# A change to a kernel

A Trainium2 kernel in Tile for eight cores. Each change is traced through the code before it is run; then its result is given, and at the end why.

## The inputs

From the reference program:

~~~python
D_MODEL = 2048
BATCH = 1
SEQ = 512
DEPTH = 1
PLE_DIM = 256
SG_HEADS = 4
SG_HEAD_DIM = 128
SG_WIDTH = SG_HEADS * SG_HEAD_DIM
SG_CHUNK = 128
SC_GROUPS = 4
SC_GROUP_DIM = 128
SC_WIDTH = SC_GROUPS * SC_GROUP_DIM
SC_KERNEL = 3
GDN_HEADS = 8
GDN_HEAD_DIM = 128
GDN_WIDTH = GDN_HEADS * GDN_HEAD_DIM
GDN_CONV = 4
GDN_CHUNK = 64
MIX_WIDTH = SG_WIDTH + SC_WIDTH + GDN_WIDTH
D_FF = 4 * D_MODEL
EPS = 1e-6
IN_SIZES = (2 * SG_WIDTH, 3 * SC_WIDTH, 3 * GDN_WIDTH, GDN_WIDTH, GDN_HEADS, GDN_HEADS)
IN_COLS = int(sum(IN_SIZES))
IN_SPLITS = [int(s) for s in np.cumsum(IN_SIZES)[:-1]]
kernel_name = "hybrid_sgu_shortconv_gdn_block"
_first_inputs = setup_float32
_narrow_inputs = setup_float32
~~~

## The kernel

This version passes the check below. Parts that the changes do not touch are left out, as marked.

~~~python
import math
from collections import deque
import numpy as np
import ml_dtypes
from concourse import mybir, bass
BF = mybir.dt.bfloat16
F32 = mybir.dt.float32
OP = mybir.AluOpType
AF = mybir.ActivationFunctionType
G8 = [list(range(8))]
ALL = ("core_a", "core_b", "hbm")
PAIR = ("core_a", "core_b")
EPS = 1e-6
def input_shard_spec():
    return {
        "p": (None, None, ALL, None),
        "sg_ln_g": (None, PAIR),
        "sg_ln_b": (None, PAIR),
        "sg_w": (None, PAIR, None, None),
        "sg_b": (None, PAIR, None),
        "sc_conv": (None, None, PAIR),
        "gdn_a_log": (None, ALL),
        "gdn_dt_bias": (None, ALL),
        "out_norm_a": (None, PAIR),
        "out_norm_b": (None, PAIR),
        "w_o": (None, None, ALL),
        "norm_ffn": (None, ALL),
        "w_ff1": (None, None, ALL),
        "w_ff2": (None, ALL, None),
    }
R_SC, R_GN, R_OA, R_OB, R_SB, R_NF, R_PLE, R_B = 0, 3, 4, 5, 6, 7, 9, 25
def constants():
    i = np.arange(128)
    I, J = i[:, None], i[None, :]
    c = {}
    c["ident"] = (I == J).astype(np.float32)
    c["ident2"] = c["ident"]
    for s in range(7):
        c["m%d" % s] = ((I >> (s + 1) == J >> (s + 1)) & ((I >> s) & 1 == 1) & ((J >> s) & 1 == 0)).astype(np.float32)
    c["tril"] = (J <= I).astype(np.float32)
    c["triu"] = (I <= J).astype(np.float32)
    c["pair"] = (I % 64 == J % 64).astype(np.float32)
    c["up"] = np.where(J > I, 1e30, 0).astype(np.float32)
    names = list(c)
    return names, np.stack([c[n] for n in names], 1).astype(ml_dtypes.bfloat16)
def kernel(tc, ins, outs):
    nc = tc.nc
    out = outs[0]
    PE, DV, AC, PO, SP = nc.tensor, nc.vector, nc.scalar, nc.gpsimd, nc.sync
    pid = SP.partition_id()
    pidv = DV.partition_id()
    pidp = PO.partition_id()
    pida = AC.partition_id()
    with tc.sbuf_pool(name="big", bufs=1) as big, tc.sbuf_pool(name="sb", bufs=1) as sb, tc.psum_pool(name="ps", bufs=1) as pp:
        BANKS = {"A": (0, 2), "B": (2, 4), "C": (6, 2)}
        def bank(name, tag, dt=F32):
            first, n = BANKS[tag]
            return pp.tile([128, 512 if dt == F32 else 1024], dt, name=name, tag=tag, bufs=n, offset=first * 2048)
        def one_bank(name, i):
            return pp.tile([128, 512], F32, name=name, offset=i * 2048)
        def st(shape, dt, name, **kw):
            return sb.tile(shape, dt, name=name, **kw)
        def at(off, shape, name, dt=BF, **kw):
            return big.tile(shape, dt, name=name, offset=off, **kw)
        def after(waiter, earlier):
            tc.add_manual_dep(waiter.ins, earlier.ins.name, mybir.DependencyInfo(mybir.DependencyClass.Sync, mybir.DependencyReason.DATA), reason="paced load")
        onesb = st([128, 128], BF, "onesb")
        DV.memset(onesb[:], 1.0)
        onec = st([128, 1], F32, "onec")
        DV.memset(onec[:], 1.0)
# ... lines 71 to 78 left out
        dumb = bank("dumb", "A")
        def keep_busy(n):
            for _ in range(n):
                PE.matmul(dumb[:], lhsT=dum[:, 0:128], rhs=dum[:], start=True, stop=True)
        with tc.manual_schedule(engines={mybir.EngineType.PE, mybir.EngineType.Activation, mybir.EngineType.DVE, mybir.EngineType.Pool}):
# ... lines 84 to 95 left out
            C = {n: cbt[:, j - 2, :] for j, n in enumerate(cn) if j >= 2}
# ... lines 97 to 99 left out
            def wload(off, col, n, name, dyn):
                t = at(off, [128, 16, n], name)
                SP.dma_start(out=t[:], in_=wbig[:, :, bass.ds(col + dyn * n, n)])
                return t
            w_ab = st([128, 16, 16], BF, "w_ab")
            SP.dma_start(out=w_ab[:], in_=wbig[:, :, 6656:6672])
            wk = at(32896, [128, 16, 128], "wk")
            for hf in range(2):
                SP.dma_start(out=wk[:, hf * 8:hf * 8 + 8, :], in_=wbig[:, hf * 8:hf * 8 + 8, bass.ds(3584 + pid * 128, 128)])
            SP.dma_start(out=cbt[:], in_=cbd[:, 2:, :])
            SP.dma_start(out=prmG[:], in_=ins["gdn_conv"][0].rearrange("j (s h c) -> j s h c", s=3, h=8)[:, :, bass.ds(pid, 1), :].rearrange("j s o c -> j s (o c)"))
            wv = wload(32896 + 8192, 4608, 128, "wv", pid)
            wq = wload(32896 + 4096, 2560, 128, "wq", pid)
# ... lines 113 to 115 left out
            for j in range(2):
                SP.dma_start(out=wsg[:, :, j, :], in_=wbig[:, :, bass.ds(512 * j + hp * 128, 128)])
            wsc = at(65792, [128, 16, 3, 128], "wsc")
            for j in (1, 2, 0):
                SP.dma_start(out=wsc[:, :, j, :], in_=wbig[:, :, bass.ds(1024 + 512 * j + hp * 128, 128)])
            xown = st([128, 4, 256], BF, "xown")
            SP.dma_start(out=xown[:], in_=ins["x"][0].rearrange("(t p) c -> p t c", p=128)[:, :, bass.ds(pid * 256, 256)])
            wo = at(78080, [128, 16, 256], "wo")
            SP.dma_start(out=wo[:], in_=ins["w_o"][0].rearrange("(k p) c -> p k c", p=128))
            wf1 = [at(86272 + 8192 * i, [128, 16, 256], "wf1_%d" % i) for i in range(4)]
            def load_ff1(i):
                return SP.dma_start(out=wf1[i][:], in_=ins["w_ff1"][0].rearrange("(k p) c -> p k c", p=128)[:, :, i * 256:(i + 1) * 256])
            load_ff1(0)
            load_ff1(1)
            nfb = st([128, 2, 512], BF, "nfb")
            for hf in range(2):
                SP.dma_start(out=nfb[hf * 64:hf * 64 + 64, :, :], in_=ins["norm_final"][:].rearrange("(b h c) -> h b c", b=2, h=2)[hf].partition_broadcast(64))
            dtb = st([128, 2], BF, "dtb")
            PO.dma_start(out=dtb[:, 0:1], in_=ins["gdn_dt_bias"][:, :].partition_broadcast(128).rearrange("p a b -> p (a b)"))
            PO.dma_start(out=dtb[:, 1:2], in_=ins["gdn_a_log"][:, :].partition_broadcast(128).rearrange("p a b -> p (a b)"))
            prmB = st([R_B, 128], BF, "prmB")
            PO.dma_start(out=prmB[R_SC:R_SC + 3, :], in_=ins["sc_conv"][0])
            PO.dma_start(out=prmB[R_GN:R_GN + 1, :], in_=ins["gdn_norm"][:, :])
            PO.dma_start(out=prmB[R_OA:R_OA + 1, :], in_=ins["out_norm_a"][:, :])
            PO.dma_start(out=prmB[R_OB:R_OB + 1, :], in_=ins["out_norm_b"][:, :])
            PO.dma_start(out=prmB[R_SB:R_SB + 1, :], in_=ins["sg_b"][0])
            PO.dma_start(out=prmB[R_NF:R_NF + 2, :], in_=ins["norm_ffn"][0].rearrange("(r c) -> r c", c=128))
            PO.dma_start(out=prmB[R_PLE:R_PLE + 16, :], in_=ins["norm_ple"][0].rearrange("(r c) -> r c", c=128))
            ones32 = st([128, 128], F32, "ones32")
            DV.memset(ones32[:], 1.0)
# ... lines 146 to 149 left out
            eal = st([128, 1], F32, "eal")
            AC.activation(out=eal[:], in_=dtb[:, 1:2], func=AF.Exp)
            def rsq(o, i):
                PO.tensor_tensor(out=o, in0=i, in1=mhalf[:, 0:o.shape[-1]], op=OP.pow)
            def param_cols(prm, n, name, tag="A"):
                b = bank(name + "b", tag, BF)
                PE.transpose(b[:, 0:n], prm[:], ident[0:n, 0:n])
                t = st([128, n], F32, name)
                DV.tensor_copy(out=t[:], in_=b[:, 0:n])
                return t
            pcA = param_cols(prmA, 16, "pcA")
            sqx = at(139520, [128, 16, 512], "sqx")
# ... lines 162 to 164 left out
            for i in range(4):
                for j in range(4):
                    k = 4 * i + j
                    src = xT[i][:, j, :]
                    if j == 1 or j == 3:
                        AC.activation(out=sqx[:, k, :], in_=src, func=AF.Square)
                    else:
                        (DV if j == 0 else PO).tensor_tensor(out=sqx[:, k, :], in0=src, in1=src, op=OP.mult)
                    DV.tensor_scalar(out=xnT[:, k, 2:514], in0=src, scalar1=pcA[:, k:k + 1], scalar2=None, op0=OP.mult)
                for j in (0, 1, 3, 2):
                    for t in range(4):
                        PE.matmul(ssb[:, t:t + 1], lhsT=sqx[:, 4 * i + j, t * 128:(t + 1) * 128], rhs=onesb[:, 0:1], start=False, stop=(i == 3 and j == 2 and t == 3))
                keep_busy(4 if i < 3 else 1)
            ab = bank("ab", "C")
            def ab_mm(i):
                for k in range(16):
                    PE.matmul(ab[:, i * 16:i * 16 + 16], lhsT=xnT[:, k, 2 + i * 128:2 + i * 128 + 128], rhs=w_ab[:, k, :], start=(k == 0), stop=(k == 15))
            for i in range(4):
                ab_mm(i)
            sst = st([128, 4], F32, "sst")
            DV.tensor_scalar(out=sst[:], in0=ssb[:, 0:4], scalar1=1.0 / 2048, scalar2=EPS, op0=OP.mult, op1=OP.add)
            rx = st([128, 4], F32, "rx")
            rsq(rx[:], sst[:])
            sgw_raw = st([128, 128], BF, "sgw_raw")
            PO.dma_start(out=sgw_raw[:], in_=ins["sg_w"][0, 0])
            lnb = st([128, 2, 128], BF, "lnb")
            PO.dma_start(out=lnb[:, 0, :], in_=ins["sg_ln_g"][:, :].partition_broadcast(128).rearrange("p a b -> p (a b)"))
            PO.dma_start(out=lnb[:, 1, :], in_=ins["sg_ln_b"][:, :].partition_broadcast(128).rearrange("p a b -> p (a b)"))
            pt = st([64, 256], BF, "pt")
            PO.dma_start(out=pt[:], in_=ins["p"][0, 0])
            xh = at(57472, [128, 16, 258], "xh")
            tha = (pida % 2) * 256
            th_ = (pidp % 2) * 256
            def xh_copy(q):
                AC.copy(out=xh[:, q * 4:q * 4 + 4, :], in_=xnT[:, q * 4:q * 4 + 4, bass.ds(tha, 258)])
            xh_copy(0)
            xh_copy(1)
            def rows_diag(r, n):
                dd = at(147712, [128, 4, 128], "rsd", tag="rsd", bufs=2)
                for c in range(n):
                    DV.tensor_scalar(out=dd[:, c, :], in0=ident, scalar1=r[:, c:c + 1], scalar2=None, op0=OP.mult)
                return dd
            def rows_mm(dd, n, name, tag):
                w = bank(name + "rw", tag)
                for c in range(n):
                    PE.matmul(w[:, c * 128:(c + 1) * 128], lhsT=onesb[:], rhs=dd[:, c, :], start=True, stop=True)
                return w
            def sum_cols(sq, n, name, tag):
                b = bank(name + "ss", tag)
                for c in range(n):
                    PE.matmul(b[:, c:c + 1], lhsT=sq[:, c * 128:(c + 1) * 128], rhs=onesb[:, 0:1], start=True, stop=True)
                return b[:, 0:n]
            dgc = st([128, 15, 128], BF, "dgc")
            rdx = rows_diag(rx, 4)
# ... lines 219 to 244 left out
            def need(key):
                while key not in V:
                    fill(0.01 - owed[0])
            def later(cost, f):
                todo.append((cost, f))
            V = {}
            def mm_job(name, n_mm, cost, mm, tag="A"):
                def step(i):
                    def f():
                        if i == 0:
                            V[name] = bank(name, tag)
                        mm(V[name], i)
                    return f
                return [(cost, step(i)) for i in range(n_mm)]
            def proj_job(w, name):
                return mm_job(name, 16, 0.263, lambda b, k: PE.matmul(b[:], lhsT=w[:, k, :], rhs=xnT[:, k, 2:514], start=(k == 0), stop=(k == 15)))
            def silu2(y, name):
                th = at(143616, [128, 512], "th", tag="th", bufs=2)
                AC.activation(out=th[:], in_=y, func=AF.Tanh, scale=0.5)
                o = st([128, 512], BF, name)
                DV.scalar_tensor_tensor(out=o[:], in0=th[:], scalar=1.0, in1=y, op0=OP.add, op1=OP.mult)
                return o
            def pre_(name):
                pre = st([128, 515], BF, "pre", tag="pre", bufs=2)
                DV.memset(pre[:, 0:3], 0.0)
                DV.tensor_tensor(out=pre[:, 3:515], in0=V[name + "p"][:], in1=rrow[:, 2:514], op=OP.mult)
                V[name + "pre"] = pre
            def cv_(s, name):
                pre = V[name + "pre"]
                cv = bank(name + "cv", "A")
                for j in range(4):
                    PE.matmul(cv[:], lhsT=dgc[:, 4 * s + j, :], rhs=pre[:, j:j + 512], start=(j == 0), stop=(j == 3))
                V[name + "2"] = silu2(cv[:], name + "2")
            def sq_(name):
                sq = at(145664, [128, 512], "sq", tag="sq", bufs=2)
                AC.activation(out=sq[:], in_=V[name + "2"][:], func=AF.Square)
                V[name + "sq"] = sq
            def tok(src, name, tag):
                b = bank(name, tag, BF)
                for c in range(4):
                    PE.transpose(b[:, c * 128:(c + 1) * 128], src[:, c * 128:(c + 1) * 128], ident)
                return b[:, 0:512].rearrange("p (c d) -> p c d", c=4)
            def bc(col):
                return col.unsqueeze(2).broadcast_to([128, 4, 128])
            CH = [slice(c * 128, (c + 1) * 128) for c in range(4)]
# ... lines 290 to 299 left out
            def vt_():
                vt = tok(V["v2"], "vt", "C")
                DV.tensor_tensor(out=vk[:, :, 0:128], in0=vt, in1=bc(V["hbr"][:]), op=OP.mult)
                V["vt"] = vt
            def q_ss():
                b = sum_cols(V["qsq"][:], 4, "q", "C")
                bq = st([128, 4], F32, "bq")
                DV.tensor_scalar(out=bq[:], in0=b, scalar1=4 * EPS, scalar2=128 * EPS, op0=OP.add, op1=OP.mult)
                V["bq"] = bq
# ... lines 309 to 323 left out
            def uv_mm(b, i):
                n, k = i // 16, i % 16
                PE.matmul(b[:, n * 256:(n + 1) * 256], lhsT=xh[:, k, 2 + n * 128:2 + n * 128 + 128], rhs=wsg[:, k, :, :].rearrange("p a b -> p (a b)"), start=(k == 0), stop=(k == 15))
# ... lines 327 to 348 left out
                    PO.tensor_scalar(out=dgc[:, 12 + j, :], in0=ident, scalar1=V["pcB"][:, R_SC + j:R_SC + j + 1], scalar2=None, op0=OP.mult)
# ... lines 350 to 360 left out
                DV.tensor_scalar(out=zg[:], in0=z2[:], scalar1=V["pcB"][:, R_GN:R_GN + 1], scalar2=0.5, op0=OP.mult, op1=OP.mult)
# ... lines 362 to 392 left out
            def sc_mm(j):
                lo, n = (2, 256) if j == 0 else (0, 258)
                return mm_job("scp%d" % j, 16, 0.134, lambda b, k: PE.matmul(b[:, 0:n], lhsT=wsc[:, k, j, :], rhs=xh[:, k, lo:258], start=(k == 0), stop=(k == 15)))
# ... lines 396 to 410 left out
                    DV.scalar_tensor_tensor(out=ya[:], in0=fb[:, n * 128:(n + 1) * 128], scalar=V["pcB"][:, R_SB:R_SB + 1], in1=V["g2"][:, n, 0, :], op0=OP.add, op1=OP.mult)
# ... lines 412 to 425 left out
            def yat_():
                b = bank("yaT", "C")
                for n in range(2):
                    PE.matmul(b[:, n * 128:(n + 1) * 128], lhsT=V["ya"][n][:], rhs=V["da"][n][:], start=True, stop=True)
                AC.activation(out=ysg[:], in_=b[:, 0:256], func=AF.Copy, scale=V["pcB"][:, R_OA:R_OA + 1])
            def sc1_():
                gcs_ = st([128, 258], BF, "gcs")
                DV.tensor_tensor(out=gcs_[:], in0=V["scp1"][:, 0:258], in1=V["rh2"][:], op=OP.mult)
                V["gcs"] = gcs_
            def sc2_():
                gm = st([128, 258], BF, "gm")
                DV.tensor_tensor(out=gm[:], in0=V["scp2"][:, 0:258], in1=V["gcs"][:], op=OP.mult)
                V["gm"] = gm
# ... lines 439 to 458 left out
            def y_ss():
                b = sum_cols(V["ybq"][:], 2, "y", "C")
                v = st([128, 2], F32, "yv")
                DV.tensor_scalar(out=v[:], in0=b, scalar1=1.0 / 128, scalar2=EPS, op0=OP.mult, op1=OP.add)
                rsq(v[:], v[:])
                V["ydd"] = rows_diag(v, 2)
            def y_out():
                w = rows_mm(V["ydd"], 2, "y", "C")
                DV.scalar_tensor_tensor(out=ysc[:], in0=V["yb"][:], scalar=V["pcB"][:, R_OB:R_OB + 1], in1=w[:, 0:256], op0=OP.mult, op1=OP.mult)
# ... lines 468 to 526 left out
            UT = [None, None]
            def mask(e, s):
                e.tensor_tensor(out=nM[s][:], in0=negA[:], in1=C["m%d" % s].unsqueeze(1).broadcast_to([128, 4, 128]), op=OP.mult)
# ... lines 530 to 548 left out
            def scal_a():
                DV.tensor_tensor(out=gd[:], in0=gcol[:, 4:8], in1=gcol[:, 0:4], op=OP.subtract)
                AC.activation(out=egc[:, 0:8], in_=gcol[:], func=AF.Exp)
                AC.activation(out=egc[:, 8:12], in_=gd[:], func=AF.Exp)
                AC.activation(out=erow[:], in_=grow[:], func=AF.Exp)
            def scal_b():
                DV.tensor_tensor(out=bex[:], in0=beta[:], in1=egc[:, 0:4], op=OP.mult)
                DV.tensor_tensor(out=bex[:], in0=bex[:], in1=kr2[:], op=OP.mult)
                DV.scalar_tensor_tensor(out=hbr[:], in0=beta[:], scalar=0.5, in1=kr[:], op0=OP.mult, op1=OP.mult)
                V["hbr"] = hbr
            def kt_():
                V["kt"] = tok(k2_, "kt", "C")
            def kbe_():
                DV.tensor_tensor(out=vk[:, :, 128:256], in0=V["kt"], in1=bc(bex[:]), op=OP.mult)
            def ktail_():
                DV.tensor_tensor(out=ktail[:], in0=V["kt"], in1=bc(egc[:, 8:12]), op=OP.mult)
            extra = deque([scal_a, scal_b, kt_, kbe_, ktail_])
            Ws = [None, None]
            def half(name, i):
                return pp.tile([128, 512], F32, name=name, tag="inv%d" % i, bufs=1, offset=(2 + i) * 2048)
# ... lines 569 to 601 left out
            U = [UT[c // 2][:, 0, (c % 2) * 128:(c % 2) * 128 + 128] for c in range(4)]
# ... lines 603 to 619 left out
            xc = ex.__enter__()
            def send(j, src):
                xc.remote_dma_broadcast_einops(yA[j][:], src[:], remote_sem=xc.sems[j], repeat="R p f -> S p R f")
                order.append(j)
            S = [None] * 4
# ... lines 625 to 630 left out
            def s_first(c):
                sb_[c] = bank("sb%d" % c, "B")
                PE.matmul(sb_[c][:, 0:128], lhsT=ktail[:, c, :], rhs=sol[:, c, 0:128], start=True, stop=(c == 0))
# ... lines 634 to 642 left out
            def v_part(c):
                vb = bank("vn%d" % c, "B")
                PE.matmul(vb[:, 0:128], lhsT=nkcdT[:, CH[c]], rhs=S[c][:], start=True, stop=True)
                DV.tensor_tensor(out=vnew[:, c, :], in0=vb[:, 0:128], in1=sol[:, c, 0:128], op=OP.add)
            def mn_part(c):
                b = bank("mn%d" % c, "B")
                PE.matmul(b[:, 0:128], lhsT=sol[:, c, 128:256], rhs=ktail[:, c, :], start=True, stop=True)
                AC.activation(out=mn[:, CH[c]], in_=b[:, 0:128], func=AF.Copy, scale=-1.0)
# ... lines 651 to 672 left out
            def o_norm_c(h):
                w = rows_mm(V["odd%d" % h], 2, "o%d" % h, "B")
                yc[h] = st([128, 256], BF, "yc%d" % h)
                DV.tensor_tensor(out=yc[h][:], in0=w[:, 0:256], in1=V["og%d" % h][:], op=OP.mult)
# ... lines 677 to 708 left out
            for j in order:
                xc.wait_inc(xc.sems[j], 16, acquire=[yA[j][:]])
            ex.__exit__(None, None, None)
            pcB = V["pcB"]
            hg = at(135424, [128, 2, 512], "hg")
            hr = at(137472, [128, 8, 2, 64], "hr")
            h2 = [bank("h2_%d" % c, "C") for c in range(2)]
            CT = [slice(0, 128), slice(128, 256)]
            for ct in range(2):
                PE.matmul(h2[ct][:], lhsT=rrow[:, 0:1].broadcast_to([128, 128]), rhs=wo[:, 0:2, :], start=True, stop=False)
                for i in range(4):
                    PE.matmul(h2[ct][:, CH[i]], lhsT=xown[:, i, CT[ct]], rhs=ident, start=False, stop=False)
            def wo_part(j, ct, last):
                if j < 2:
                    for k in range(8):
                        PE.matmul(h2[ct][:, j * 256:j * 256 + 256], lhsT=wo[:, 8 + k, CT[ct]], rhs=yA[j][:, k, :], start=False, stop=(last and k == 7))
                else:
                    for k in range(4):
                        PE.matmul(h2[ct][:], lhsT=wo[:, 4 * (j - 2) + k, CT[ct]], rhs=yA[j][:, 2 * k:2 * k + 2, :], start=False, stop=(last and k == 3))
            for j in order[:3]:
                for ct in range(2):
                    wo_part(j, ct, False)
            hA = [at(119040 + 8192 * c, [128, 8, 512], "hA%d" % c) for c in range(2)]
            hT = st([128, 16, 64], BF, "hT")
            with tc.collective(replica_groups=G8, shared_outs=[hA[0][:], hA[1][:], hT[:]], sems=3) as cc:
                for ct in range(2):
                    wo_part(order[3], ct, True)
                    AC.activation(out=hg[:, ct, :], in_=h2[ct][:], func=AF.Copy, scale=pcB[:, R_NF + ct:R_NF + ct + 1])
                    cc.remote_dma_broadcast_einops(hA[ct][:], hg[:, ct, :], remote_sem=cc.sems[ct], repeat="R p f -> S p R f")
                    DV.tensor_copy(out=hr[:, :, ct, :], in_=h2[ct][:].rearrange("p (s t) -> p s t", s=8))
                cc.remote_dma_broadcast_einops(hT[:].rearrange("p (r a) f -> p r a f", a=2), hr[:], remote_sem=cc.sems[2], rearrange="R p S a f -> S p R a f")
                for ct in range(2):
                    cc.wait_inc(cc.sems[ct], 16, acquire=[hA[ct][:]])
                cc.wait_inc(cc.sems[2], 16, acquire=[hT[:]])
            hid = at(135424, [128, 8, 512], "hid")
            def ff1_part(b, m, ct):
                first = None
                for r in range(8):
                    i_ = PE.matmul(b[:], lhsT=wf1[m // 2][:, 2 * r + ct, (m % 2) * 128:(m % 2) * 128 + 128], rhs=hA[ct][:, r, :], start=(ct == 0 and r == 0), stop=(ct == 1 and r == 7))
                    first = first or i_
                return first
            def ff1_end(b, m):
                r = st([128, 512], BF, "rl1", tag="rl1", bufs=2)
                AC.activation(out=r[:], in_=b[:], func=AF.Relu)
                DV.tensor_tensor(out=hid[:, m, :], in0=r[:], in1=r[:], op=OP.mult)
            wf2 = [at(4096 * k, [128, 2048], "wf2_%d" % k) for k in range(8)]
            wg = [at((32896 if k < 8 else 86272) + 4096 * (k % 8), [128, 2048], "wg%d" % k) for k in range(16)]
            wp = at(65792, [128, 2, 2048], "wp")
            def load_gate(k):
                after(SP.dma_start(out=wg[k][:], in_=ins["w_ple_gate"][0, k * 128:(k + 1) * 128, :]), firsts[0])
            fb1 = [one_bank("f1_%d" % m, m) for m in range(4)]
            firsts = [ff1_part(fb1[m], m, 0) for m in range(4)]
            after(load_ff1(2), firsts[0])
            after(load_ff1(3), firsts[0])
            for k in range(8):
                after(SP.dma_start(out=wf2[k][:], in_=ins["w_ff2"][0, k * 128:(k + 1) * 128, :]), firsts[0])
            after(SP.dma_start(out=wp[:], in_=ins["w_ple_proj"][0].rearrange("(k p) c -> p k c", p=128)), firsts[0])
            for k in range(8):
                load_gate(k)
            for m in range(4):
                ff1_part(fb1[m], m, 1)
                ff1_end(fb1[m], m)
            for k in range(8, 12):
                load_gate(k)
            hq = at(82176, [128, 16, 64], "hq")
            PO.tensor_tensor(out=hq[:], in0=hT[:], in1=hT[:], op=OP.mult)
            b = one_bank("hss", 6)
            for k in range(16):
                PE.matmul(b[0:64, 0:1], lhsT=hq[:, k, :], rhs=onesb[:, 0:1], start=(k == 0), stop=(k == 15))
            rv = st([64, 1], F32, "rv")
            DV.tensor_scalar(out=rv[:], in0=b[0:64, 0:1], scalar1=1.0 / 2048, scalar2=EPS, op0=OP.mult, op1=OP.add)
            DV.reciprocal(out=rv[:], in_=rv[:])
            rdg = st([64, 64], F32, "rdg")
            DV.tensor_scalar(out=rdg[:], in0=ident[0:64, 0:64], scalar1=rv[:], scalar2=None, op0=OP.mult)
            b = one_bank("r2b", 7)
            PE.matmul(b[:, 0:64], lhsT=ones32[0:64, :], rhs=rdg[:], start=True, stop=True)
            r2 = st([128, 64], F32, "r2")
            DV.tensor_copy(out=r2[:], in_=b[:, 0:64])
            b = pp.tile([128, 1024], BF, name="ptp", offset=6 * 2048)
            for k in range(2):
                PE.transpose(b[:, k * 64:(k + 1) * 64], pt[:, k * 128:(k + 1) * 128], ident[0:64, 0:64])
            pT = st([128, 2, 64], BF, "pT")
            DV.tensor_copy(out=pT[:].rearrange("p a b -> p (a b)"), in_=b[:, 0:128])
            for m in range(4, 8):
                b = one_bank("f1_%d" % m, m - 4)
                ff1_part(b, m, 0)
                ff1_part(b, m, 1)
                ff1_end(b, m)
                if m == 5:
                    load_gate(12)
                    load_gate(13)
            load_gate(14)
            load_gate(15)
            pj = at(78080, [128, 2, 512], "pj")
            for bb in range(2):
                b = one_bank("pjb%d" % bb, 6 + bb)
                for k in range(2):
                    for hf in range(2):
                        c0 = bb * 1024 + hf * 512
                        PE.matmul(b[hf * 64:hf * 64 + 64, :], lhsT=pT[:, k, :], rhs=wp[:, k, c0:c0 + 512], start=(k == 0), stop=(k == 1), tile_position=(0, hf * 64))
                AC.activation(out=pj[:, bb, :], in_=b[:], func=AF.Copy, scale=0.5)
            PIECES = [(0, 4), (4, 4), (8, 4), (12, 2), (14, 2)]
            snd = [at(143616 + 1024 * lo, [128, 8, n, 64], "snd%d" % q) for q, (lo, n) in enumerate(PIECES)]
            rcv = [at(119040 + 1024 * lo, [128, 8, n, 64], "rcv%d" % q) for q, (lo, n) in enumerate(PIECES)]
            h3 = at(73984, [128, 16, 64], "h3")
            h3g = at(76032, [128, 16, 64], "h3g")
            gt = [one_bank("gt%d" % i, 4 + i) for i in range(2)]
            ht = [one_bank("ht%d" % i, 6 + i) for i in range(2)]
            pair = st([128, 128], F32, "pair")
            PO.tensor_copy(out=pair[:], in_=C["pair"])
            def ff2_cols(q, j):
                lo, n = PIECES[q]
                b = pp.tile([128, 512], F32, name="f2", tag="f2", bufs=3, offset=0)
                c0 = (lo + j) * 128
                for k in range(8):
                    PE.matmul(b[:], lhsT=wf2[k][:, c0:c0 + 128], rhs=hid[:, k, :], start=(k == 0), stop=(k == 7))
                o = snd[q][:, :, j, :]
                src = b[:].rearrange("p (s t) -> p s t", s=8)
                AC.copy(out=o, in_=src)
                if j == n - 1:
                    cc.remote_dma_broadcast_einops(rcv[q][:], snd[q][:], remote_sem=cc.sems[q], rearrange="R p S a f -> S p R a f")
                    cc.wait_inc(cc.sems[q], 16, acquire=[rcv[q][:]])
            def sum_piece(q):
                lo, n = PIECES[q]
                b = one_bank("f2s%d" % q, 3)
                for r in range(8):
                    PE.matmul(b[:, 0:n * 64], lhsT=ident, rhs=rcv[q][:, r, :, :], start=(r == 0), stop=(r == 7))
                t = at(84224, [128, 4, 64], "h3t", F32, tag="h3t", bufs=2)
                ks = slice(lo, lo + n)
                DV.tensor_tensor(out=t[:, 0:n, :], in0=b[:, 0:n * 64].rearrange("p (a f) -> p a f", a=n), in1=r2[:].unsqueeze(1).broadcast_to([128, n, 64]), op=OP.mult)
                DV.tensor_tensor(out=h3[:, ks, :], in0=t[:, 0:n, :], in1=hT[:, ks, :], op=OP.add)
                DV.tensor_tensor(out=h3g[:, ks, :], in0=h3[:, ks, :], in1=pcB[:, R_PLE + lo:R_PLE + lo + n].unsqueeze(2).broadcast_to([128, n, 64]), op=OP.mult)
            def gate_piece(q):
                lo, n = PIECES[q]
                for k in range(lo, lo + n):
                    hf = (k // 4) % 2
                    PE.matmul(ht[k // 8][hf * 64:hf * 64 + 64, (k % 4) * 128:(k % 4) * 128 + 128], lhsT=h3[:, k, :], rhs=ident, start=True, stop=True, tile_position=(0, hf * 64))
                for k in range(lo, lo + n):
                    for bb in range(2):
                        for hf in range(2):
                            c0 = bb * 1024 + hf * 512
                            PE.matmul(gt[bb][hf * 64:hf * 64 + 64, :], lhsT=h3g[:, k, :], rhs=wg[k][:, c0:c0 + 512], start=(k == 0), stop=(k == 15), tile_position=(0, hf * 64))
            with tc.collective(replica_groups=G8, shared_outs=[r[:] for r in rcv], sems=len(PIECES)) as cc:
                for q, j in ((0, 0), (0, 1), (0, 2), (0, 3), (1, 0), (1, 1)):
                    ff2_cols(q, j)
                sum_piece(0)
                ff2_cols(1, 2)
                gate_piece(0)
                ff2_cols(1, 3)
                ff2_cols(2, 0)
                ff2_cols(2, 1)
                sum_piece(1)
                ff2_cols(2, 2)
                gate_piece(1)
                ff2_cols(2, 3)
                ff2_cols(3, 0)
                ff2_cols(3, 1)
                sum_piece(2)
                ff2_cols(4, 0)
                ff2_cols(4, 1)
                gate_piece(2)
            sum_piece(3)
            gate_piece(3)
            sum_piece(4)
            gate_piece(4)
            def toknorm(src, name, bk):
                s2 = st([128, 2], F32, name + "s")
                for bb in range(2):
                    AC.activation(out=st([128, 512], BF, "jk", tag="jk")[:], in_=src[bb], func=AF.Square, accum_out=s2[:, bb:bb + 1])
                b = one_bank(name, bk)
                PE.matmul(b[:, 0:2], lhsT=pair[:], rhs=s2[:], start=True, stop=True)
                t = st([128, 2], F32, name + "t")
                DV.tensor_copy(out=t[:], in_=b[:, 0:2])
                v = st([128, 1], F32, name + "v")
                DV.tensor_tensor(out=v[:], in0=t[:, 0:1], in1=t[:, 1:2], op=OP.add)
                DV.tensor_scalar(out=v[:], in0=v[:], scalar1=1.0 / 2048, scalar2=EPS, op0=OP.mult, op1=OP.add)
                rsq(v[:], v[:])
                return v
            r3 = toknorm([ht[0][:], ht[1][:]], "n3", 0)
            r3h = st([128, 1], F32, "r3h")
            DV.tensor_scalar(out=r3h[:], in0=r3[:], scalar1=0.5, scalar2=None, op0=OP.mult)
            h4 = at(82176, [128, 2, 512], "h4", F32)
            for bb in range(2):
                tg = st([128, 512], BF, "tg", tag="tg", bufs=2)
                AC.activation(out=tg[:], in_=gt[bb][:], func=AF.Tanh, scale=r3h[:])
                DV.scalar_tensor_tensor(out=tg[:], in0=tg[:], scalar=1.0, in1=pj[:, bb, :], op0=OP.add, op1=OP.mult)
                DV.tensor_tensor(out=h4[:, bb, :], in0=ht[bb][:], in1=tg[:], op=OP.add)
            r4 = toknorm([h4[:, 0, :], h4[:, 1, :]], "n4", 1)
            fo = at(80128, [128, 2, 512], "fo")
            fA = [at(119040 + 8192 * bb, [128, 8, 512], "fA%d" % bb) for bb in range(2)]
            ov_ = out[0].rearrange("(r t) (b h c) -> h b t r c", r=8, b=2, h=2)
            with tc.collective(replica_groups=G8, shared_outs=[fA[0][:], fA[1][:]], sems=2) as cc:
                for bb in range(2):
                    DV.scalar_tensor_tensor(out=fo[:, bb, :], in0=h4[:, bb, :], scalar=r4[:], in1=nfb[:, bb, :], op0=OP.mult, op1=OP.mult)
                    cc.remote_dma_broadcast_einops(fA[bb][:], fo[:, bb, :], remote_sem=cc.sems[bb], repeat="R p f -> S p R f")
                    cc.wait_inc(cc.sems[bb], 16, acquire=[fA[bb][:]])
            for bb in range(2):
                for hf in range(2):
                    (SP if hf else AC).dma_start(out=ov_[hf, bb], in_=fA[bb][hf * 64:hf * 64 + 64, :, :])
~~~

## The check

Each version is built for the chip and then run in the instruction-level simulator with its race detector on. The run must end, and the outputs must be finite and agree with the reference within bounds. A version can fail by a data race, a semaphore race, a deadlock, NaN or inf, wrong values, a read of memory that it has not written, or a refusal by the build. The simulator fills memory that was never written with NaN and refuses most reads of bytes that still belong to an earlier tile. Tile gives a tile its slot at its first write; tiles of one tag take their slots in the order in which the code first writes them, while other ready work may be reordered; a deadlock over slots is found when the kernel is built. The race detector takes semaphore waits and drains, with what follows from them, as order. Queue order serves between TensorE's matmuls and transposes, except in the row-tile case below; on another engine it does not order a compute instruction's write after an earlier compute instruction's read, whatever the distance. It also counts as data races, when nothing orders them, two engines on one PSUM bank and 32-partition quadrant, reads included; two matmuls from different row tiles of one tiling mode into one bank and quadrant; and two Pool instructions in which different Q7 cores both read or both write the same 16 partitions, the cores being counted from each operand's start partition. A wait on an engine's compute instruction covers its earlier compute instructions. Most reads of SBUF or PSUM bytes last written under another tensor's name are refused, padding included.

## Change 1, to the kernel above

~~~diff
--- before.py
+++ after.py
@@ -13,7 +13,6 @@
 EPS = 1e-6
 def input_shard_spec():
     return {
-        "p": (None, None, ALL, None),
         "sg_ln_g": (None, PAIR),
         "sg_ln_b": (None, PAIR),
         "sg_w": (None, PAIR, None, None),
@@ -39,7 +38,7 @@
         c["m%d" % s] = ((I >> (s + 1) == J >> (s + 1)) & ((I >> s) & 1 == 1) & ((J >> s) & 1 == 0)).astype(np.float32)
     c["tril"] = (J <= I).astype(np.float32)
     c["triu"] = (I <= J).astype(np.float32)
-    c["pair"] = (I % 64 == J % 64).astype(np.float32)
+    c["pair"] = (I % 32 == J % 32).astype(np.float32)
     c["up"] = np.where(J > I, 1e30, 0).astype(np.float32)
     names = list(c)
     return names, np.stack([c[n] for n in names], 1).astype(ml_dtypes.bfloat16)
@@ -127,9 +126,9 @@
                 return SP.dma_start(out=wf1[i][:], in_=ins["w_ff1"][0].rearrange("(k p) c -> p k c", p=128)[:, :, i * 256:(i + 1) * 256])
             load_ff1(0)
             load_ff1(1)
-            nfb = st([128, 2, 512], BF, "nfb")
-            for hf in range(2):
-                SP.dma_start(out=nfb[hf * 64:hf * 64 + 64, :, :], in_=ins["norm_final"][:].rearrange("(b h c) -> h b c", b=2, h=2)[hf].partition_broadcast(64))
+            nfb = st([128, 512], BF, "nfb")
+            for q in range(4):
+                SP.dma_start(out=nfb[q * 32:q * 32 + 32, :], in_=ins["norm_final"][q * 512:(q + 1) * 512].partition_broadcast(32))
             dtb = st([128, 2], BF, "dtb")
             PO.dma_start(out=dtb[:, 0:1], in_=ins["gdn_dt_bias"][:, :].partition_broadcast(128).rearrange("p a b -> p (a b)"))
             PO.dma_start(out=dtb[:, 1:2], in_=ins["gdn_a_log"][:, :].partition_broadcast(128).rearrange("p a b -> p (a b)"))
@@ -191,7 +190,8 @@
             PO.dma_start(out=lnb[:, 0, :], in_=ins["sg_ln_g"][:, :].partition_broadcast(128).rearrange("p a b -> p (a b)"))
             PO.dma_start(out=lnb[:, 1, :], in_=ins["sg_ln_b"][:, :].partition_broadcast(128).rearrange("p a b -> p (a b)"))
             pt = st([64, 256], BF, "pt")
-            PO.dma_start(out=pt[:], in_=ins["p"][0, 0])
+            for h in range(2):
+                PO.dma_start(out=pt[h * 32:h * 32 + 32, :], in_=ins["p"][0, 0, bass.ds(pidp * 32 + h * 256, 32), :])
             xh = at(57472, [128, 16, 258], "xh")
             tha = (pida % 2) * 256
             th_ = (pidp % 2) * 256
@@ -735,7 +735,7 @@
                     wo_part(order[3], ct, True)
                     AC.activation(out=hg[:, ct, :], in_=h2[ct][:], func=AF.Copy, scale=pcB[:, R_NF + ct:R_NF + ct + 1])
                     cc.remote_dma_broadcast_einops(hA[ct][:], hg[:, ct, :], remote_sem=cc.sems[ct], repeat="R p f -> S p R f")
-                    DV.tensor_copy(out=hr[:, :, ct, :], in_=h2[ct][:].rearrange("p (s t) -> p s t", s=8))
+                    DV.tensor_copy(out=hr[:, :, ct, :].rearrange("p s (h t) -> p h s t", h=2), in_=h2[ct][:].rearrange("p (h s t) -> p h s t", h=2, s=8))
                 cc.remote_dma_broadcast_einops(hT[:].rearrange("p (r a) f -> p r a f", a=2), hr[:], remote_sem=cc.sems[2], rearrange="R p S a f -> S p R a f")
                 for ct in range(2):
                     cc.wait_inc(cc.sems[ct], 16, acquire=[hA[ct][:]])
@@ -756,6 +756,7 @@
             wp = at(65792, [128, 2, 2048], "wp")
             def load_gate(k):
                 after(SP.dma_start(out=wg[k][:], in_=ins["w_ple_gate"][0, k * 128:(k + 1) * 128, :]), firsts[0])
+            keep_busy(6)
             fb1 = [one_bank("f1_%d" % m, m) for m in range(4)]
             firsts = [ff1_part(fb1[m], m, 0) for m in range(4)]
             after(load_ff1(2), firsts[0])
@@ -772,6 +773,11 @@
                 load_gate(k)
             hq = at(82176, [128, 16, 64], "hq")
             PO.tensor_tensor(out=hq[:], in0=hT[:], in1=hT[:], op=OP.mult)
+            def f1_full(m):
+                b = one_bank("f1_%d" % m, m - 4)
+                ff1_part(b, m, 0)
+                ff1_part(b, m, 1)
+                ff1_end(b, m)
             b = one_bank("hss", 6)
             for k in range(16):
                 PE.matmul(b[0:64, 0:1], lhsT=hq[:, k, :], rhs=onesb[:, 0:1], start=(k == 0), stop=(k == 15))
@@ -780,6 +786,7 @@
             DV.reciprocal(out=rv[:], in_=rv[:])
             rdg = st([64, 64], F32, "rdg")
             DV.tensor_scalar(out=rdg[:], in0=ident[0:64, 0:64], scalar1=rv[:], scalar2=None, op0=OP.mult)
+            f1_full(4)
             b = one_bank("r2b", 7)
             PE.matmul(b[:, 0:64], lhsT=ones32[0:64, :], rhs=rdg[:], start=True, stop=True)
             r2 = st([128, 64], F32, "r2")
@@ -789,119 +796,152 @@
                 PE.transpose(b[:, k * 64:(k + 1) * 64], pt[:, k * 128:(k + 1) * 128], ident[0:64, 0:64])
             pT = st([128, 2, 64], BF, "pT")
             DV.tensor_copy(out=pT[:].rearrange("p a b -> p (a b)"), in_=b[:, 0:128])
-            for m in range(4, 8):
-                b = one_bank("f1_%d" % m, m - 4)
-                ff1_part(b, m, 0)
-                ff1_part(b, m, 1)
-                ff1_end(b, m)
-                if m == 5:
-                    load_gate(12)
-                    load_gate(13)
+            f1_full(5)
+            load_gate(12)
+            load_gate(13)
+            f1_full(6)
+            f1_full(7)
             load_gate(14)
             load_gate(15)
             pj = at(78080, [128, 2, 512], "pj")
-            for bb in range(2):
-                b = one_bank("pjb%d" % bb, 6 + bb)
+            for h in range(2):
+                b = one_bank("pjb%d" % h, 6 + h)
                 for k in range(2):
-                    for hf in range(2):
-                        c0 = bb * 1024 + hf * 512
-                        PE.matmul(b[hf * 64:hf * 64 + 64, :], lhsT=pT[:, k, :], rhs=wp[:, k, c0:c0 + 512], start=(k == 0), stop=(k == 1), tile_position=(0, hf * 64))
-                AC.activation(out=pj[:, bb, :], in_=b[:], func=AF.Copy, scale=0.5)
-            PIECES = [(0, 4), (4, 4), (8, 4), (12, 2), (14, 2)]
-            snd = [at(143616 + 1024 * lo, [128, 8, n, 64], "snd%d" % q) for q, (lo, n) in enumerate(PIECES)]
-            rcv = [at(119040 + 1024 * lo, [128, 8, n, 64], "rcv%d" % q) for q, (lo, n) in enumerate(PIECES)]
+                    for q in range(4):
+                        PE.matmul(b[q * 32:q * 32 + 32, :], lhsT=pT[:, k, h * 32:h * 32 + 32], rhs=wp[:, k, q * 512:(q + 1) * 512], start=(k == 0), stop=(k == 1), tile_position=(0, q * 32))
+                AC.activation(out=pj[:, h, :], in_=b[:], func=AF.Copy, scale=0.5)
+            PIECES = [[(0, 8), (8, 8)], [(0, 6), (6, 6), (12, 2), (14, 2)]]
+            snd = [[at(143616 + 8192 * h + 512 * lo, [128, 8, n, 32], "snd%d%d" % (h, q)) for q, (lo, n) in enumerate(PIECES[h])] for h in range(2)]
+            rcv = [[at(119040 + 8192 * h + 512 * lo, [128, 8, n, 32], "rcv%d%d" % (h, q)) for q, (lo, n) in enumerate(PIECES[h])] for h in range(2)]
+            fA = [at(143616 if h == 0 else 119040, [128, 8, 512], "fA%d" % h) for h in range(2)]
             h3 = at(73984, [128, 16, 64], "h3")
             h3g = at(76032, [128, 16, 64], "h3g")
+            fo = at(80128, [128, 2, 512], "fo")
+            h4 = [at(82176 + 2048 * h, [128, 512], "h4_%d" % h, F32) for h in range(2)]
             gt = [one_bank("gt%d" % i, 4 + i) for i in range(2)]
             ht = [one_bank("ht%d" % i, 6 + i) for i in range(2)]
             pair = st([128, 128], F32, "pair")
             PO.tensor_copy(out=pair[:], in_=C["pair"])
-            def ff2_cols(q, j):
-                lo, n = PIECES[q]
-                b = pp.tile([128, 512], F32, name="f2", tag="f2", bufs=3, offset=0)
-                c0 = (lo + j) * 128
+            ss3 = [None, None]
+            hs = [None, None]
+            def ff2_tile(h, j):
+                q = [i for i, (lo, n) in enumerate(PIECES[h]) if lo <= j < lo + n][0]
+                lo, n = PIECES[h][q]
+                b = pp.tile([128, 512], F32, name="f2", tag="f2", bufs=2, offset=0)
                 for k in range(8):
-                    PE.matmul(b[:], lhsT=wf2[k][:, c0:c0 + 128], rhs=hid[:, k, :], start=(k == 0), stop=(k == 7))
-                o = snd[q][:, :, j, :]
-                src = b[:].rearrange("p (s t) -> p s t", s=8)
-                AC.copy(out=o, in_=src)
-                if j == n - 1:
-                    cc.remote_dma_broadcast_einops(rcv[q][:], snd[q][:], remote_sem=cc.sems[q], rearrange="R p S a f -> S p R a f")
-                    cc.wait_inc(cc.sems[q], 16, acquire=[rcv[q][:]])
-            def sum_piece(q):
-                lo, n = PIECES[q]
-                b = one_bank("f2s%d" % q, 3)
-                for r in range(8):
-                    PE.matmul(b[:, 0:n * 64], lhsT=ident, rhs=rcv[q][:, r, :, :], start=(r == 0), stop=(r == 7))
-                t = at(84224, [128, 4, 64], "h3t", F32, tag="h3t", bufs=2)
-                ks = slice(lo, lo + n)
-                DV.tensor_tensor(out=t[:, 0:n, :], in0=b[:, 0:n * 64].rearrange("p (a f) -> p a f", a=n), in1=r2[:].unsqueeze(1).broadcast_to([128, n, 64]), op=OP.mult)
-                DV.tensor_tensor(out=h3[:, ks, :], in0=t[:, 0:n, :], in1=hT[:, ks, :], op=OP.add)
-                DV.tensor_tensor(out=h3g[:, ks, :], in0=h3[:, ks, :], in1=pcB[:, R_PLE + lo:R_PLE + lo + n].unsqueeze(2).broadcast_to([128, n, 64]), op=OP.mult)
-            def gate_piece(q):
-                lo, n = PIECES[q]
+                    PE.matmul(b[:, 0:256], lhsT=wf2[k][:, j * 128:(j + 1) * 128], rhs=hid[:, k, h * 256:h * 256 + 256], start=(k == 0), stop=(k == 7))
+                AC.copy(out=snd[h][q][:, :, j - lo, :], in_=b[:, 0:256].rearrange("p (s t) -> p s t", s=8))
+                if j == lo + n - 1:
+                    sem = cc.sems[2 * h + q]
+                    cc.remote_dma_broadcast_einops(rcv[h][q][:], snd[h][q][:], remote_sem=sem, rearrange="R p S a f -> S p R a f")
+                    cc.wait_inc(sem, 16, acquire=[rcv[h][q][:]])
+            def sum_piece(h, q):
+                lo, n = PIECES[h][q]
+                w = n * 32
+                src = rcv[h][q][:].rearrange("p r a f -> p r (a f)")
+                rb = r2[:, h * 32:h * 32 + 32].unsqueeze(1).broadcast_to([128, n, 32])
+                ks, fs = slice(lo, lo + n), slice(h * 32, h * 32 + 32)
+                last = h == 1 and q >= 2
+                t = at(71936, [128, 8, 32], "h3t", F32, tag="h3t")
+                if last:
+                    b = one_bank("f2s%d" % q, 3)
+                    for r in range(8):
+                        PE.matmul(b[:, 0:w], lhsT=ident, rhs=src[:, r, :], start=(r == 0), stop=(r == 7))
+                    sm = b[:, 0:w].rearrange("p (a f) -> p a f", a=n)
+                else:
+                    t1 = at(65792, [128, 4, 256], "t1", F32, tag="t1")
+                    DV.tensor_tensor(out=t1[:, :, 0:w], in0=src[:, 0:4, :], in1=src[:, 4:8, :], op=OP.add)
+                    t2 = at(69888, [128, 2, 256], "t2", F32, tag="t2")
+                    DV.tensor_tensor(out=t2[:, :, 0:w], in0=t1[:, 0:2, 0:w], in1=t1[:, 2:4, 0:w], op=OP.add)
+                    DV.tensor_tensor(out=t[:, 0:n, :].rearrange("p a f -> p (a f)"), in0=t2[:, 0, 0:w], in1=t2[:, 1, 0:w], op=OP.add)
+                    sm = t[:, 0:n, :]
+                DV.tensor_tensor(out=t[:, 0:n, :], in0=sm, in1=rb, op=OP.mult)
+                DV.tensor_tensor(out=h3[:, ks, fs], in0=t[:, 0:n, :], in1=hT[:, ks, fs], op=OP.add)
+                DV.tensor_tensor(out=h3g[:, ks, fs], in0=h3[:, ks, fs], in1=pcB[:, R_PLE + lo:R_PLE + lo + n].unsqueeze(2).broadcast_to([128, n, 32]), op=OP.mult)
+                if q == 0:
+                    hs[h] = at(72960, [128, 16, 32], "hs", tag="hs")
+                    ss3[h] = one_bank("ss3_%d" % h, 2)
+                (DV if last else PO).tensor_tensor(out=hs[h][:, ks, :], in0=h3[:, ks, fs], in1=h3[:, ks, fs], op=OP.mult)
+            def gate_piece(h, q):
+                lo, n = PIECES[h][q]
+                fs = slice(h * 32, h * 32 + 32)
                 for k in range(lo, lo + n):
-                    hf = (k // 4) % 2
-                    PE.matmul(ht[k // 8][hf * 64:hf * 64 + 64, (k % 4) * 128:(k % 4) * 128 + 128], lhsT=h3[:, k, :], rhs=ident, start=True, stop=True, tile_position=(0, hf * 64))
+                    for qq in range(4):
+                        PE.matmul(gt[h][qq * 32:qq * 32 + 32, :], lhsT=h3g[:, k, fs], rhs=wg[k][:, qq * 512:(qq + 1) * 512], start=(k == 0), stop=(k == 15), tile_position=(0, qq * 32))
                 for k in range(lo, lo + n):
-                    for bb in range(2):
-                        for hf in range(2):
-                            c0 = bb * 1024 + hf * 512
-                            PE.matmul(gt[bb][hf * 64:hf * 64 + 64, :], lhsT=h3g[:, k, :], rhs=wg[k][:, c0:c0 + 512], start=(k == 0), stop=(k == 15), tile_position=(0, hf * 64))
-            with tc.collective(replica_groups=G8, shared_outs=[r[:] for r in rcv], sems=len(PIECES)) as cc:
-                for q, j in ((0, 0), (0, 1), (0, 2), (0, 3), (1, 0), (1, 1)):
-                    ff2_cols(q, j)
-                sum_piece(0)
-                ff2_cols(1, 2)
-                gate_piece(0)
-                ff2_cols(1, 3)
-                ff2_cols(2, 0)
-                ff2_cols(2, 1)
-                sum_piece(1)
-                ff2_cols(2, 2)
-                gate_piece(1)
-                ff2_cols(2, 3)
-                ff2_cols(3, 0)
-                ff2_cols(3, 1)
-                sum_piece(2)
-                ff2_cols(4, 0)
-                ff2_cols(4, 1)
-                gate_piece(2)
-            sum_piece(3)
-            gate_piece(3)
-            sum_piece(4)
-            gate_piece(4)
-            def toknorm(src, name, bk):
-                s2 = st([128, 2], F32, name + "s")
-                for bb in range(2):
-                    AC.activation(out=st([128, 512], BF, "jk", tag="jk")[:], in_=src[bb], func=AF.Square, accum_out=s2[:, bb:bb + 1])
-                b = one_bank(name, bk)
-                PE.matmul(b[:, 0:2], lhsT=pair[:], rhs=s2[:], start=True, stop=True)
-                t = st([128, 2], F32, name + "t")
-                DV.tensor_copy(out=t[:], in_=b[:, 0:2])
-                v = st([128, 1], F32, name + "v")
-                DV.tensor_tensor(out=v[:], in0=t[:, 0:1], in1=t[:, 1:2], op=OP.add)
-                DV.tensor_scalar(out=v[:], in0=v[:], scalar1=1.0 / 2048, scalar2=EPS, op0=OP.mult, op1=OP.add)
+                    for qq in range(4):
+                        PE.matmul(ss3[h][qq * 32:qq * 32 + 32, 0:1], lhsT=hs[h][:, k, :], rhs=onesb[:, 0:1], start=(k == 0), stop=(k == 15), tile_position=(0, qq * 32))
+                for k in range(lo, lo + n):
+                    qq = k // 4
+                    PE.matmul(ht[h][qq * 32:qq * 32 + 32, (k % 4) * 128:(k % 4) * 128 + 128], lhsT=h3[:, k, fs], rhs=ident, start=True, stop=True, tile_position=(0, qq * 32))
+            E_ = {}
+            def ep_a(h):
+                v = st([128, 1], F32, "r3h%d" % h)
+                DV.tensor_scalar(out=v[:], in0=ss3[h][:, 0:1], scalar1=4.0 / 2048, scalar2=4 * EPS, op0=OP.mult, op1=OP.add)
                 rsq(v[:], v[:])
-                return v
-            r3 = toknorm([ht[0][:], ht[1][:]], "n3", 0)
-            r3h = st([128, 1], F32, "r3h")
-            DV.tensor_scalar(out=r3h[:], in0=r3[:], scalar1=0.5, scalar2=None, op0=OP.mult)
-            h4 = at(82176, [128, 2, 512], "h4", F32)
-            for bb in range(2):
+                E_["r3h"] = v
+            def ep_b(h):
                 tg = st([128, 512], BF, "tg", tag="tg", bufs=2)
-                AC.activation(out=tg[:], in_=gt[bb][:], func=AF.Tanh, scale=r3h[:])
-                DV.scalar_tensor_tensor(out=tg[:], in0=tg[:], scalar=1.0, in1=pj[:, bb, :], op0=OP.add, op1=OP.mult)
-                DV.tensor_tensor(out=h4[:, bb, :], in0=ht[bb][:], in1=tg[:], op=OP.add)
-            r4 = toknorm([h4[:, 0, :], h4[:, 1, :]], "n4", 1)
-            fo = at(80128, [128, 2, 512], "fo")
-            fA = [at(119040 + 8192 * bb, [128, 8, 512], "fA%d" % bb) for bb in range(2)]
-            ov_ = out[0].rearrange("(r t) (b h c) -> h b t r c", r=8, b=2, h=2)
-            with tc.collective(replica_groups=G8, shared_outs=[fA[0][:], fA[1][:]], sems=2) as cc:
-                for bb in range(2):
-                    DV.scalar_tensor_tensor(out=fo[:, bb, :], in0=h4[:, bb, :], scalar=r4[:], in1=nfb[:, bb, :], op0=OP.mult, op1=OP.mult)
-                    cc.remote_dma_broadcast_einops(fA[bb][:], fo[:, bb, :], remote_sem=cc.sems[bb], repeat="R p f -> S p R f")
-                    cc.wait_inc(cc.sems[bb], 16, acquire=[fA[bb][:]])
-            for bb in range(2):
-                for hf in range(2):
-                    (SP if hf else AC).dma_start(out=ov_[hf, bb], in_=fA[bb][hf * 64:hf * 64 + 64, :, :])
+                AC.activation(out=tg[:], in_=gt[h][:], func=AF.Tanh, scale=E_["r3h"][:])
+                DV.scalar_tensor_tensor(out=tg[:], in0=tg[:], scalar=1.0, in1=pj[:, h, :], op0=OP.add, op1=OP.mult)
+                DV.tensor_tensor(out=h4[h][:], in0=ht[h][:], in1=tg[:], op=OP.add)
+            def ep_c(h):
+                s4 = st([128, 1], F32, "s4_%d" % h)
+                AC.activation(out=st([128, 512], BF, "jk", tag="jk")[:], in_=h4[h][:], func=AF.Square, accum_out=s4[:])
+                E_["s4"] = s4
+            def ep_d(h):
+                b = one_bank("n4_%d" % h, 3)
+                PE.matmul(b[:, 0:1], lhsT=pair[:], rhs=E_["s4"][:], start=True, stop=True)
+                v = st([128, 1], F32, "r4_%d" % h)
+                DV.tensor_scalar(out=v[:], in0=b[:, 0:1], scalar1=1.0 / 2048, scalar2=EPS, op0=OP.mult, op1=OP.add)
+                rsq(v[:], v[:])
+                E_["r4"] = v
+            def ep_e(h):
+                DV.scalar_tensor_tensor(out=fo[:, h, :], in0=h4[h][:], scalar=E_["r4"][:], in1=nfb[:], op0=OP.mult, op1=OP.mult)
+                sem = cc.sems[6 + h]
+                cc.remote_dma_broadcast_einops(fA[h][:], fo[:, h, :], remote_sem=sem, repeat="R p f -> S p R f")
+                cc.wait_inc(sem, 16, acquire=[fA[h][:]])
+            def ep_f(h):
+                ov = out[0, h * 256:(h + 1) * 256, :].rearrange("(r t) (q c) -> q t r c", r=8, q=4)
+                for q in range(4):
+                    (SP if q % 2 == 0 or h == 0 else AC).dma_start(out=ov[q], in_=fA[h][q * 32:q * 32 + 32, :, :])
+            with tc.collective(replica_groups=G8, shared_outs=[r[:] for rr in rcv for r in rr] + [f[:] for f in fA], sems=8) as cc:
+                for j in range(16):
+                    ff2_tile(0, j)
+                    if j == 13:
+                        sum_piece(0, 0)
+                for j in range(6):
+                    ff2_tile(1, j)
+                    if j == 3:
+                        sum_piece(0, 1)
+                gate_piece(0, 0)
+                gate_piece(0, 1)
+                ep_a(0)
+                ff2_tile(1, 6)
+                ff2_tile(1, 7)
+                ep_b(0)
+                ff2_tile(1, 8)
+                ff2_tile(1, 9)
+                ep_c(0)
+                sum_piece(1, 0)
+                ff2_tile(1, 10)
+                ep_d(0)
+                ff2_tile(1, 11)
+                ep_e(0)
+                ff2_tile(1, 12)
+                ff2_tile(1, 13)
+                gate_piece(1, 0)
+                ff2_tile(1, 14)
+                sum_piece(1, 1)
+                ff2_tile(1, 15)
+                gate_piece(1, 1)
+                for q in (2, 3):
+                    sum_piece(1, q)
+                    gate_piece(1, q)
+                ep_a(1)
+                ep_b(1)
+                ep_c(1)
+                ep_d(1)
+                ep_e(1)
+            ep_f(0)
+            ep_f(1)
~~~

### Trace

1. Hunks in order.
 - `"p"` leaves the shard spec, so every core holds 512 rows. `c["pair"]` becomes modulo 32.
 - `nfb` becomes [128, 512], loaded in four 32-partition slices. `pt` is loaded as two 32-row blocks indexed by `pidp`.
 - The `hr` copy regroups tokens as (h s t).
 - `keep_busy(6)` before `fb1` writes `dumb`, tag "A", banks 0-1.
 - `f1_full` splits the m = 4..7 loop; banks 0..3.
 - `pj` goes to 32-column tiles.
 - `PIECES`, `snd`, `rcv` are split by half; `fA` moves to 143616 and 119040; `h4`, `t1`, `t2`, `h3t`, `hs` get offsets; `f2` has bufs=2; `ss3` takes bank 2; `f2s` and `n4` bank 3.
 - One collective replaces two: eight semaphores, and `shared_outs` lists six `rcv` and two `fA`.

2. Token layout. Core s now owns tokens h*256 + s*32 + t. `hr[:, :, ct, :]` as p h s t has three free dims, matching `h2` as p (h s t). `pt` rows h*32.. read `pidp * 32 + h * 256`; the maximum end is 224 + 256 + 32 = 512, in range, and the queue is Pool with Pool's own id. `ff2_tile` takes hid columns h*256..+256, viewed s=8, t=32. The layouts agree.

3. Features. Partition q*32+t holds feature q*512+c. `pj` uses wp columns q*512, `gt` uses `qq * 512`, `ht` puts k at quadrant k//4, column (k%4)*128, and `nfb` reads `norm_final[q*512:(q+1)*512]`. Output `"(r t) (q c) -> q t r c"` agrees. `pair` with I%32 sums the four quadrants of a token.

4. Scales. `ep_a` forms (4*ss/2048 + 4*EPS)^-0.5, half of the rsqrt, which the tanh takes. `ep_d` uses plain 1/2048. Values agree.

5. Bytes. `wp` is 65792..73984. `t1` 65792..69888, `t2` ..71936, `h3t` ..72960, `hs` ..73984: all lie over `wp`, whose last reader is the `pj` matmul. `h3` 73984, `h3g` 76032, `pj` 78080, `fo` 80128..82176, `h4_0` 82176..84224, `h4_1` ..86272, just below `wg8`. n=6 gives w=192, within 256. No overlap of live tiles here.

6. PSUM. `f2` uses banks 0-1, `ss3` 2, `f2s` and `n4` 3, `gt` 4-5, `ht` 6-7. Does `start=(k == 0)` of one quadrant clear another? The PSUM page of the Trainium skill puts the zero region at bank times the quadrants written, so four column tiles of M=32 are independent. Repeated starts in `ht` fall on columns that never accumulate. All `tile_position` rows are 0, so no different row tiles meet. `ss3_1` is first written in gate_piece(1, 0), after `ep_a(0)` read `ss3_0`.

7. Operands. No Pool instruction touches PSUM: `hs` is built from `h3` in SBUF and `rsq` works on SBUF. VectorE instructions have at most one PSUM input (`sm` with `rb`, `ht` with `tg`). Semaphore indices: h=0 gives 0,1; h=1 gives 2..5; `6 + h` gives 6,7; eight declared.

8. Engine order. `sum_piece(0, 0)` sits after tile (0,13), its data having been sent after tile (0,7). PE's gate_piece(0, 0) and (0, 1) follow tile (1,5), needing DVE sums that do not depend on later PE work. `ep_d(0)` needs `s4` from ScalarE, issued before tile (1,10)'s copy. Apart from slots, no cycle.

9. `keep_busy(6)`. `dumb = bank("dumb", "A")` is written at the start and, in printed lines, last in the xT loop. A tile's release depends on all its accessors, so it now holds one of tag A's two slots until just before `f1_0`. The printed users of A (`mm_job`, `cv_`, `param_cols`) would share the other slot. Does that close a cycle? If `cv_` is emitted in the middle of another projection's 16 steps, it waits for a bank whose release needs later PE matmuls. The order comes from `fill`, partly left out, and whether an unseen line already calls `keep_busy` late is not visible. This stays a possible deadlock.

10. `fA` in one collective. The bytes of `fA[0]` are 143616..151808; `snd[0]` pieces are 143616..147712 and 147712..151808: the same. `fA[1]` is 119040..127232; `rcv[0]` pieces cover the same. The old code put `fA` in a separate collective, entered after all `rcv` readers had been issued. The new line is `shared_outs=[r[:] for rr in rcv for r in rr] + [f[:] for f in fA], sems=8`.

11. What claims a shared out? A peer may write only once the owner has declared the buffer free, and a collective has ready signals for which its peers wait. If that declaration is made at entry for the whole list, it counts as first access of `rcv[0]` and `fA[1]` together. `fA[1]` then needs the release of `rcv[0]`, whose readers (`sum_piece(0, 0)`) come after data that wait for the declaration: a cycle. Likewise `fA[0]` would be claimed before `snd[0]`; the first AC.copy into `snd[0][0]` would wait for the release of `fA[0]`, which needs `ep_f(0)`, which needs `snd[0]`. Either is a slot deadlock found in the build.

12. The other reading: each buffer is claimed at its own first remote write. For `fA[1]`, a peer sends after my tile (1,15) arrived there; my PE passed gate_piece(0, 1) earlier, so my reads of `rcv[0]` are over. For `fA[0]`, a peer sends after `sum_piece(1, 0)`, hence after my piece (1,0) arrived, but my transfer of `snd[0][1]` to a third core is not thereby complete: the DMA page says that issue order does not give completion order. Without a per-buffer ready signal this is a possible race. The printed lines do not show which reading holds.

13. Weighing. Arithmetic, layouts, banks and operand rules close. The open points are the aliased shared outs of one collective and the longer life of `dumb`. Both lead first to a slot deadlock at build; the race in step 12 arises only if the build succeeds. The forecast is a deadlock, with a pass if ready signals are per buffer and `dumb` was already long-lived.

Verdict before the run: it deadlocks (chance of passing: 40 in 100).

### Result

The version deadlocked.

~~~text
concourse.bass_interp.DeadlockException: Deadlock detected!
Tile qp_589 (needed by I-590, InstMatmult from kernel.py::260) is waiting for a slot of tag 'A' of pool 'ps' (bufs=2); all of that tag's slots are held by dumb_123, vp_511.
If the tiles on a line above must be live at the same time, raise bufs= for their tag or give some of them another tag.
If tiles on the same bytes must be live at the same time, give one of them other bytes, for example with offset= or a larger ring window.
Core 0, ins I-591, InstMatmult from kernel.py::260 deadlocked waiting for instruction I-590, InstMatmult from kernel.py::260 to start in instruction I-591
Core 0, ins I-594, InstMatmult from kernel.py::580 deadlocked waiting for instruction I-591, InstMatmult from kernel.py::260 to start in instruction I-594
Core 0, ins I-595, InstMatmult from kernel.py::580 deadlocked waiting for instruction I-594, InstMatmult from kernel.py::580 to start in instruction I-595
Core 0, ins I-596, InstTensorCopy from kernel.py::581 deadlocked waiting for instruction I-595, InstMatmult from kernel.py::580 to complete in instruction I-596
Core 0, ins I-596, InstTensorCopy from kernel.py::581 deadlocked waiting for instruction I-594, InstMatmult from kernel.py::580 to complete in instruction I-596
Core 0, ins I-598, InstMatmult from kernel.py::585 deadlocked waiting for instruction I-595, InstMatmult from kernel.py::580 to start in instruction I-598
Core 0, ins I-599, InstMatmult from kernel.py::585 deadlocked waiting for instruction I-598, InstMatmult from kernel.py::585 to start in instruction I-599
Core 0, ins I-600, InstTensorCopy from kernel.py::586 deadlocked waiting for instruction I-599, InstMatmult from kernel.py::585 to complete in instruction I-600
Core 0, ins I-600, InstTensorCopy from kernel.py::586 deadlocked waiting for instruction I-598, InstMatmult from kernel.py::585 to complete in instruction I-600
[cut]
~~~

## Trying a fix

Step 9 found it: the message, cut at its end, names tag 'A' of pool 'ps' (bufs=2), held by dumb_123 and vp_511, while qp_589 waits at I-590. The added `keep_busy(6)` extends `dumb`. The late matmuls need a tile of their own.

~~~diff
--- before.py
+++ after.py
@@ -757,5 +757,7 @@
             def load_gate(k):
                 after(SP.dma_start(out=wg[k][:], in_=ins["w_ple_gate"][0, k * 128:(k + 1) * 128, :]), firsts[0])
-            keep_busy(6)
+            dumb2 = one_bank("dumb2", 0)
+            for _ in range(6):
+                PE.matmul(dumb2[:], lhsT=onesb[:], rhs=wo[:, 0:2, :], start=True, stop=True)
             fb1 = [one_bank("f1_%d" % m, m) for m in range(4)]
             firsts = [ff1_part(fb1[m], m, 0) for m in range(4)]
~~~

`dumb` again ends with its earlier users, so `qp` can take its slot. `dumb2` occupies bank 0 just before `f1_0`, on the same engine and row tile; `onesb` and `wo` are still live there, and `hq` and `pj` merely follow its reads. No SBUF bytes are added. The open risk is steps 11 and 12: `fA` shares bytes with `snd` and `rcv` in one collective, which this deadlock may have hidden. Chance of passing: 66 in 100.

The patched version deadlocked.

~~~text
concourse.bass_interp.DeadlockException: Deadlock detected!
Tile fA1_1505 (needed by I-1517, InstRemoteDMABroadcastHostgenTriggerAnt from kernel.py::910) is waiting for a slot of tag 'offset=119040 bytes=8192 bufs=1 align_bytes=32' of pool 'big' (bufs=1); live tiles on the bytes of that tag's free slots: rcv00_1498, rcv01_1499.
Tile f2_1539 (needed by I-1540, InstMatmult from kernel.py::834) is waiting for a slot of tag 'f2' (without tag= or offset=, a tile's tag is its name) of pool 'ps' (bufs=2); all of that tag's slots are held by f2_1519, f2_1529.
If the tiles on a line above must be live at the same time, raise bufs= for their tag or give some of them another tag.
If tiles on the same bytes must be live at the same time, give one of them other bytes, for example with offset= or a larger ring window.
[cut]
~~~

### A second try, on top of the first

The `dumb` fault is gone; the one it hid, foreseen in step 11, shows. I-1517 needs fA1_1505, while rcv00_1498 and rcv01_1499 hold its bytes at 119040. I-1517 is numbered before f2_1519, so the whole `shared_outs` list is claimed at entry, before `sum_piece(0, 0)` can read `rcv[0]`. The second line fits `fA[0]` over `snd[0]` at 143616: likely the copies wait for it, so f2_1519 and f2_1529 stay held and I-1540 gets no f2 slot; the message is cut. The printed offsets leave no free 8192 bytes below 160000, so with them unchanged the claim must come later. It can come after `sum_piece(0, 1)`, when every access of `snd[0]` and `rcv[0]` is issued, and before tile (1,5) sends: a second collective there serves `rcv[1]` and `fA`.

~~~diff
--- before.py
+++ after.py
@@ -835,5 +835,5 @@
                 AC.copy(out=snd[h][q][:, :, j - lo, :], in_=b[:, 0:256].rearrange("p (s t) -> p s t", s=8))
                 if j == lo + n - 1:
-                    sem = cc.sems[2 * h + q]
+                    sem = cc.sems[q]
                     cc.remote_dma_broadcast_einops(rcv[h][q][:], snd[h][q][:], remote_sem=sem, rearrange="R p S a f -> S p R a f")
                     cc.wait_inc(sem, 16, acquire=[rcv[h][q][:]])
@@ -901,5 +901,5 @@
             def ep_e(h):
                 DV.scalar_tensor_tensor(out=fo[:, h, :], in0=h4[h][:], scalar=E_["r4"][:], in1=nfb[:], op0=OP.mult, op1=OP.mult)
-                sem = cc.sems[6 + h]
+                sem = cc.sems[4 + h]
                 cc.remote_dma_broadcast_einops(fA[h][:], fo[:, h, :], remote_sem=sem, repeat="R p f -> S p R f")
                 cc.wait_inc(sem, 16, acquire=[fA[h][:]])
@@ -908,13 +908,15 @@
                 for q in range(4):
                     (SP if q % 2 == 0 or h == 0 else AC).dma_start(out=ov[q], in_=fA[h][q * 32:q * 32 + 32, :, :])
-            with tc.collective(replica_groups=G8, shared_outs=[r[:] for rr in rcv for r in rr] + [f[:] for f in fA], sems=8) as cc:
+            with tc.collective(replica_groups=G8, shared_outs=[r[:] for r in rcv[0]], sems=2) as cc:
                 for j in range(16):
                     ff2_tile(0, j)
                     if j == 13:
                         sum_piece(0, 0)
-                for j in range(6):
+                for j in range(4):
                     ff2_tile(1, j)
-                    if j == 3:
-                        sum_piece(0, 1)
+                sum_piece(0, 1)
+            with tc.collective(replica_groups=G8, shared_outs=[r[:] for r in rcv[1]] + [f[:] for f in fA], sems=6) as cc:
+                for j in (4, 5):
+                    ff2_tile(1, j)
                 gate_piece(0, 0)
                 gate_piece(0, 1)
~~~

The compute order is unchanged. The first collective uses two semaphores, the second indices 0 to 3 for `rcv[1]` and 4, 5 for `fA`, eight in all. At the second entry `fA[0]` waits only for finished sends of `snd[0]`, `fA[1]` only for sums already issued, so no cycle remains. Risks are a race between adjacent collectives, or a hidden fault in the epilogue, which neither build has reached; consecutive collectives already occur in the passing kernel. Chance of passing: 77 in 100.

The patched version passed the check.

The passing check confirms both repairs together, `dumb2` and the second collective. `dumb2` alone deadlocked; the second collective was not run without it. It was not run on a chip. The patch cures both slot faults shown and keeps the layout, half split and late matmuls; these read `onesb` and `wo` instead of `dum`. It gives up the single collective: `rcv[1]` is now announced after `sum_piece(0, 1)`. That the copies waited for `fA[0]` remains likely.

## Why change 1 failed

Two slot rules decide the case. A slot is freed only after every accessor of its tile has finished. `dumb` did no harm before the change because its last printed use stood in the xT loop, ahead of the projections. With the late use, `dumb` and `vp` held both slots when `qp` needed one. What kept `vp` from being freed first is not printed.

The second rule is shown by the second message: a collective claims its whole `shared_outs` list on entry, so two entries cannot share bytes when one must be used before the other is free. The same holds for a local source such as `snd[0]`, first written after that entry. Before the change, `fA` had its own collective, entered after all readers of `rcv` had been issued.

On a chip. The build stops while the instructions are being ordered, so no program exists and nothing reaches a chip.

The trace in hindsight. The forecast was right, and both open points of step 13 were real. Step 9 found the first, yet stopped at "possible deadlock", since `fill` is partly left out; the run shows that `dumb` was not already long-lived. Its example, a `cv_` in the middle of another projection, is not the case reported: the tile that waits is the projection tile `qp`. Nothing in the messages speaks against step 8's "Apart from slots, no cycle".

Step 11 stated the second as one of two readings, and the second run bears it out: the claim comes on entry, so step 12's reading, with its race, does not apply. The patched version, with `fA` claimed after the last issued use of `snd[0]` and `rcv[0]`, passed. Steps 9 and 11 decided the case.

To carry over. When a late call reuses a helper that writes a tile allocated early under a shared tag, count the tag's slots over the whole stretch to the new last access, and check whether the tiles in between can live in what remains. When collectives are merged, treat every shared out as claimed on entry, and check that none lies on bytes that are still to be used first under another name.
